# A change to a kernel

A Trainium2 kernel in raw Bass. Each change is traced through the code before it is run; then its result is given, and at the end why.

## The inputs

From the reference program:

~~~python
D_MODEL = 1024
BATCH = 1
SEQ = 256
DEPTH = 2
N_A = DEPTH // 2
N_B = DEPTH - N_A
CONV_WIDTH = 31
N_HEADS = 8
HEAD_DIM = 64
V_DIM = 2 * HEAD_DIM
QK_WIDTH = 2 * N_HEADS * HEAD_DIM
V_WIDTH = N_HEADS * V_DIM
N_BUCKETS = 32
MAX_DISTANCE = 128
Q_BLOCK = 128
N_EXPERTS = 16
N_GROUPS = 4
EXPERTS_PER_GROUP = N_EXPERTS // N_GROUPS
TOP_K = 2
D_EXPERT = 512
ALPHA = (2.0 * DEPTH) ** 0.25
BETA = (8.0 * DEPTH) ** -0.25
LN_EPS = 1e-5
DEPTH_2 = 1
ATTN_HEADS = 8
ATTN_KV_GROUPS = 2
IDX_HEADS = 4
IDX_DIM = 64
TOPK_MAX = 256
NUM_BUCKETS = 32
HGRN_HEADS = 4
HGRN_DIM = 128
HGRN_CHUNK = 64
CONV_W = 512
CONV_K = 3
D_FF = 4 * D_MODEL
ATTN_W = ATTN_HEADS * HEAD_DIM
KV_W = ATTN_KV_GROUPS * HEAD_DIM
HGRN_W = HGRN_HEADS * HGRN_DIM
N_BRANCH = 3
EPS = 1e-6
SPLITS = (ATTN_W, KV_W, KV_W,
          IDX_HEADS * IDX_DIM, IDX_DIM, IDX_HEADS,
          HGRN_W, HGRN_W, HGRN_W, HGRN_W,
          CONV_W, CONV_W, CONV_W,
          N_BRANCH * D_MODEL)
def setup_inputs(seed=0):
    out = dict(first_inputs(seed))
    for name, value in second_inputs(seed + 1).items():
        if name != "x":
            out[name + "_2"] = value
    return out
def setup_inputs(seed=0):
    import zlib
    import numpy as np
    out = dict(_drawn_inputs(seed))
    spreads = {}
    factors = {'b_subln_g': 2.743,
     'q_norm_g_2': 8.0,
     'k_norm_g_2': 8.0,
     'hgrn_norm_g_2': 8.0,
     'ln_mlp_g_2': 3.355}
    for name, (base, spread) in spreads.items():
        noise = np.random.default_rng([zlib.crc32(name.encode()), seed]).standard_normal(out[name].shape)
        drawn = base * np.exp(spread * noise) if base else spread * noise
        out[name] = __import__('jax').numpy.asarray(drawn.astype(out[name].dtype))
    for name, factor in factors.items():
        out[name] = (out[name] * factor).astype(out[name].dtype)
    return out
~~~

## The kernel

This version passes the check below. Parts that the changes do not touch are left out, as marked.

~~~python
from contextlib import ExitStack
import math
import concourse.bass as bass
from concourse import mybir
F32 = mybir.dt.float32
F32R = mybir.dt.float32r
I32 = mybir.dt.int32
ALU = mybir.AluOpType
ACT = mybir.ActivationFunctionType
AX = mybir.AxisListType.X
P = 128
D = 1024
T = 256
NT = T // P
KD = D // P
HALF = 512
RING = 3
# ... lines 18 to 25 stand in the diff
EXPERTS = 16
GROUPS = 4
PER_GROUP = EXPERTS // GROUPS
PAIRS = EXPERTS // 2
CAP = 64
ROUNDS = T // CAP
MOE_RING = (0, 1, 3, 4, 2, 5, 6, 7)
MOE_FIRST = ((0, 5, 6, 7, 1, 4, 2, 3), (4, 5, 6, 7, 0, 1, 2, 3))
ALPHA = (2.0 * LAYERS) ** 0.25
# ... lines 35 to 41 left out
HH = 4
# ... lines 43 to 47 left out
           6: ("gates", 5)}
C_AQ, C_AK, C_IQ, C_IK, C_HQ, C_HF, C_HI, C_HG, C_CB, C_CC, C_CH, C_GATES = (
    0, 512, 768, 1024, 1092, 1604, 2116, 2628, 3140, 3652, 4164, 4676)
IKW = C_HQ - C_IK
# ... lines 52 to 57 stand in the diff
        def sb(name, shape, dt=F32):
            return ctx.enter_context(nc.sbuf_tensor(name, shape, dt))
        sems = {}
        def sem(name):
            if name not in sems:
                sems[name] = ctx.enter_context(nc.semaphore(name))
            return sems[name]
        ring = sb("ring", [P, RING, BLK])
# ... lines 66 to 68 left out
        for i in range(2):
            with nc.sbuf_tensor(f"rows{i}", [P, 2, D], F32) as gains:
                rows.append(gains)
            mhT = sb(f"mhT{i}", [P, 2, 4, T])
            mhT_hi.append(mhT[:, 0, :, :])
            mhT_lo.append(mhT[:, 1, :, :])
        ident = sb("ident", [P, P])
        ones = sb("ones", [P, P])
        mean_w = sb("mean_w", [P, P])
        earlier = sb("earlier", [P, P])
# ... lines 79 to 85 stand in the diff
        eps_rms = sb("eps_rms", [P, 1])
        lam = sb("lam", [P, 8])
        subg = sb("subg", [P, VD])
        qg = sb("qg", [P, HD])
        kg = sb("kg", [P, HD])
        hng = sb("hng", [P, VD])
        tables = sb("tables", [33, 2 * HEADS])
        stats = sb("stats", [P, NT, 2, 6])
# ... lines 94 to 102 left out
        x_hi = sb("x_hi", [P, KD, T])
        x_lo = sb("x_lo", [P, KD, T])
        slots = [ring[:, i, :] for i in range(RING)] + [wslots[:, i, :] for i in range(2)]
        slots += [arena[:, i * BLK:(i + 1) * BLK] for i in range(3)]
        def carve(start):
            at = [start]
            def take(*shape):
                n = math.prod(shape)
                view = arena[:, at[0]:at[0] + n]
                at[0] += n
                assert at[0] <= ARENA, at[0]
                names = "abc"[:len(shape)]
                if len(shape) > 1:
                    view = view.rearrange(f"p ({' '.join(names)}) -> p {' '.join(names)}",
                                          **dict(zip(names, shape)))
                return view
# ... lines 119 to 140 stand in the diff
        sel_u = take(2, NT, P)
        sel_T = take(2, T)
        beats = take(NG, PER_GROUP, PER_GROUP)
        ties = take(NG, PER_GROUP, PER_GROUP)
        router_x = carve(take.at[0])(KD, T)
# ... lines 146 to 150 left out
        take = carve(0)
# ... lines 152 to 162 left out
        take = carve(0)
# ... lines 164 to 208 left out
        take = carve(0)
# ... lines 210 to 212 left out
        def tiny(*shape):
            n = math.prod(shape)
            v = small[:, at[0]:at[0] + n]
            at[0] += n
            assert at[0] <= small.shape[1], at[0]
            if len(shape) > 1:
                names = "abcd"[:len(shape)]
                v = v.rearrange(f"p ({' '.join(names)}) -> p {' '.join(names)}", **dict(zip(names, shape)))
            return v
# ... lines 222 to 243 left out
        qkms = tiny(NT, 10)
        qkstd = tiny(NT, 10)
        aneg = tiny(2, 2)
        asum = tiny(NT, HEADS)
        ainv = tiny(NT, HEADS)
        top8 = tiny(8)
        iws = tiny(NT, IDX_HEADS)
        hms = tiny(NT, HH)
        hstd = tiny(NT, HH)
        one1 = tiny(1)
        mark = tiny(1)
        over_any = [sb(f"over_any{l}", [1, 1], I32) for l in range(LAYERS)]
        lines = nc.dram_tensor("bias_lines", (2 * HEADS, BIAS_LINE), F32, kind="Internal")
        biases = nc.dram_tensor("biases", (P, 2, HEADS * T), F32, kind="Internal")
        banks = [ctx.enter_context(nc.psum_tensor(f"bank{i}", [P, HALF], F32)) for i in range(8)]
        bank_ready = [sem(f"bank{i}_ready") for i in range(8)]
        bank_free = [sem(f"bank{i}_free") for i in range(8)]
        uses, count = {}, [0] * 8
        def use(label, b):
            uses[label] = (b, count[b], 0)
            count[b] += 1
# ... lines 265 to 277 left out
        def bank(label):
            return banks[uses[label][0]]
        def claim(pe, label, i=0):
            if uses[label][1] or uses[label][2]:
                pe.wait_ge(bank_free[uses[label][0]], nth(label, i))
        def ready(eng, label, i=0):
            eng.wait_ge(bank_ready[uses[label][0]], nth(label, i) + 1)
        def freed(eng, label, i=0):
            eng.wait_ge(bank_free[uses[label][0]], nth(label, i) + 1)
        def full(ins, label):
            ins.then_inc(bank_ready[uses[label][0]], 1)
        def free(ins, label):
            ins.then_inc(bank_free[uses[label][0]], 1)
# ... lines 291 to 313 left out
        def use_scatter(l, u):
            for t in range(NT):
                for h in range(2):
                    use(("sc", l, u, t, h), 4 + h)
        lin = [0]
        def use_lin(label):
            use(label, lin[0] % 4)
# ... lines 321 to 342 stand in the diff
        use_transposes("ln0")
        use_moe(0)
        use_transposes("ln1")
        for n in range(KD):
            use_lin(("k", n))
        for n in range(KD):
            use_lin(("q", n))
        for half in range(2):
# ... lines 351 to 359 left out
        for half in range(2):
# ... lines 361 to 423 left out
        def add(label, src, cols, read, per=0, slot=None):
            if slot is None:
                slot = dense_n[0] % RING
                dense_n[0] += 1
            blocks[label] = dict(slot=slot, turn=slot_n[slot], before=held[slot], src=src, cols=cols, read=read, per=per)
            slot_n[slot] += 1
            held[slot] = (label, 0)
            order.append(label)
# ... lines 432 to 435 left out
        def wide(w, c0, n):
            return w[:, c0:c0 + n].rearrange("(k p) n -> p k n", p=P)
        def deep(w):
            return w.rearrange("(k p) n -> p k n", p=P)
# ... lines 440 to 446 stand in the diff
        def expert_rows(l, kind):
            return a[f"moe_w_{kind}"][l].rearrange("e (k p) n -> p e k n", p=P)
        def add_moe(l):
            for n, (kind, e) in enumerate(MOE_BLOCKS):
                read = ("y", l, e // 2, 1) if kind == "down" else (kind, l, e // 2)
                add((kind, l, e), expert_rows(l, kind)[:, e, :, :], D if kind == "down" else HALF, read,
# ... lines 453 to 456 left out
        for half in range(2):
            add(("k", half), wide(wkv, half * HALF, HALF), HALF, ("k", 4 * half + 3))
        for half in range(2):
            add(("q", half), wide(wq, half * HALF, HALF), HALF, ("q", 4 * half + 3))
        for half in range(2):
            add(("v", half), wide(wkv, D + half * HALF, HALF), HALF, ("v", half, NT - 1))
        for half in range(2):
# ... lines 464 to 472 left out
        for name, c0 in (("cc", C_CC), ("ch", C_CH), ("cb", C_CB)):
# ... lines 474 to 481 left out
        MLP_ORDER = [("mu", 0), ("mu", 1), ("md", 0), ("md", 1)]
        mlp_slots = [(dense_n[0] + m) % RING for m in (0, 1, 0, 2)]
        for (kind, j), where in zip(MLP_ORDER, mlp_slots):
# ... lines 485 to 496 left out
        def nth_split(label, i=0):
# ... lines 498 to 520 left out
        def low(eng, ops, label, hb, i=0):
            eng.wait_ge(hi_made[hb], nth_split(label, i) + 1)
            first, later = split_before[label]
            if hb == 0 and first is not None:
                eng.wait_ge(lo0_read, nth_split(label, i))
            elif first is not None:
                if isinstance(i, int) and i == 0:
                    multiplied(eng, *first)
                elif later is not None:
                    multiplied(eng, later, i - 1)
                else:
                    multiplied(eng, first[0], i)
            ops.tensor_tensor(part(w_lo, label, hb).bitcast(F32R), ring_half(label, hb), part(w_hi, label, hb),
                              ALU.subtract).then_inc(lo_made[hb], 1)
# ... lines 535 to 538 left out
        def landed(pe, label, i=0):
            b = blocks[label]
            pe.wait_ge(slot_landed[b["slot"]], 16 * (b["turn"] + 1) + 16 * b["per"] * i)
        def was_read(eng, label, i=0):
# ... lines 543 to 563 left out
        def _(sp):
# ... lines 565 to 576 left out
            def experts(l):
                first = [(MOE_BLOCKS[n][0], l, MOE_BLOCKS[n][1]) for n in MOE_FIRST[l]]
# ... lines 579 to 595 left out
                def over_loads(r, u, n):
                    for kind in ("gate", "up", "down"):
                        for half in range(2):
                            src = expert_rows(l, kind)[:, bass.ds(2 * u + half, 1), :, :].rearrange("p e k n -> p (e k) n")
                            sp.dma_start(over_block(kind, half), src).then_inc(sem(f"over_loads{l}"), 16)
# ... lines 601 to 615 left out
            def load_mlp(m, i):
                kind, j = MLP_ORDER[m]
                if kind == "mu":
                    src = wmu[:, :, bass.ds(i * 2 + j, 1), :].rearrange("p k j n -> p k (j n)")
                else:
                    src = wmd[:, bass.ds(i * 2 + j, 1), :, :].rearrange("p j k n -> p (j k) n")
# ... lines 622 to 634 left out
        def _(pool):
            g = nc.gpsimd
            g.memset(ident[:], 0.0).then_inc(sem("c0"), 1)
            g.memset(ones[:], 1.0).then_inc(sem("c0"), 1)
            g.memset(mean_w[:], 1.0 / D).then_inc(sem("consts"), 1)
            g.memset(eps_ln[:], LN_EPS).then_inc(sem("consts"), 1)
            g.memset(one1, 1.0).then_inc(sem("consts"), 1)
            g.memset(eps_rms[:], RMS_EPS).then_inc(sem("consts"), 1)
            pool.wait_ge(sem("c0"), 2)
            g.affine_select(out=ident[:], in_=ident[:], compare_op=ALU.not_equal, fill=1.0, base=0,
                            pattern=[[-1, P]], channel_multiplier=1).then_inc(sem("ident"), 1)
            def par(dst, src, name):
                pool.dma_start(dst, src).then_inc(sem(name), 16)
# ... lines 648 to 663 left out
            g.memset(hpad[:, :, 0:CONV - 1], 0.0).then_inc(sem("hpad0"), 1)
# ... lines 665 to 673 left out
            for n, b in enumerate(LEVELS):
                m = blockmask[:, n, :].rearrange("p (c b) -> p c b", b=b)
                src = ones[:].rearrange("p (c b) -> p c b", b=b)
# ... lines 677 to 695 left out
                    load_rows(n + 2)
            def load_rows(n):
                l = n // 2
                gsrc, bsrc = (a["ln_mix_g"], a["ln_mix_b"]) if n % 2 == 0 else (a["ln_ffn_g"], a["ln_ffn_b"])
# ... lines 700 to 711 stand in the diff
            for table in range(2):
                pool.dma_start(shifted[:, table, :].rearrange("p (h k) -> p h k", h=HEADS),
                               bass.AP(lines, table * HEADS * BIAS_LINE, [[1, P], [BIAS_LINE, HEADS], [1, T]]))\
                    .then_inc(sem("shifted"), 16)
            for q in range(4):
                freed(pool, ("bias", 1, q))
# ... lines 718 to 735 left out
            for label in ("ch", "cb", "hg", *[("gates", j) for j in range(6)], ("out", 0)):
                for hb in range(2):
                    low(pool, g, label, hb)
        @blk.scalar
        def _(act):
            s = nc.scalar
            def par(dst, src, name):
# ... lines 743 to 749 stand in the diff
                if gain is None:
                    return copy(dst, src)
                if shift is None:
                    return s.activation(dst, src, ACT.Copy, scale=pcol[:, gain + c:gain + c + 1])
                return s.activation(dst, src, ACT.Identity, scale=pcol[:, gain + c:gain + c + 1],
                                    bias=pcol[:, shift + c:shift + c + 1])
# ... lines 756 to 761 left out
            def high_T(name, gain=None, shift=None):
                for b in range(4):
                    ready(act, (name, b))
                    for c in (2 * b, 2 * b + 1):
                        last = scaled(x_hi[:, c, :].bitcast(F32R), bank((name, b))[:, c % 2 * T:c % 2 * T + T], c, gain,
                                      shift)
                    last.then_inc(sem("x_hi"), 1)
            def high(label, hb, i=0):
                if hb == 0:
                    landed(act, label, i)
                if splits[label] != (0, 0):
                    act.wait_ge(hi_read[hb], nth_split(label, i))
                copy(part(w_hi, label, hb).bitcast(F32R), ring_half(label, hb)).then_inc(hi_made[hb], 1)
            def highs(label, i=0):
                for hb in range(2):
                    high(label, hb, i)
            def std(n, eps):
# ... lines 779 to 862 stand in the diff
                def gathered(u, b):
                    ready(act, ("xg", l, u, b))
                    free(copy(xg[u % 2][:, 4 * b:4 * b + 4, :], bank(("xg", l, u, b))[:].rearrange("p (c n) -> p c n", c=4)),
                         ("xg", l, u, b))
# ... lines 867 to 880 left out
                def over_copies(r, u, n):
# ... lines 882 to 890 left out
                    s.activation(sg[:, 0, :], banks[0][:], ACT.Silu).then_inc(sem(f"over_copies{l}"), 1)
                    act.wait_ge(sem(f"over_products{l}"), 5 * n - 2)
                    copy(hxT[:, 0, :, :], banks[7][:].rearrange("p (j n) -> p j n", j=4)).then_inc(sem(f"over_copies{l}"), 1)
# ... lines 894 to 924 left out
            def weights(u):
# ... lines 926 to 928 left out
                for m in range(2):
                    s.activation(prob[:, u % 2, m, 0:n], logit[:, u % 2, m, 0:n], ACT.Exp,
                                 bias=dneg[:, u % 2, m:m + 1], accum_out=dsum[:, u % 2, m:m + 1])\
# ... lines 932 to 973 left out
            s.activation(qkstd, qkms, ACT.Sqrt, scale=1.0 / HD, bias=eps_rms[:]).then_inc(sem("qk_std"), 1)
# ... lines 975 to 996 left out
            s.activation(ez, ez, ACT.Exp, scale=-1.0).then_inc(sem("hz"), 1)
            act.wait_ge(sem("hz"), 2)
            s.activation(ez, ez, ACT.Ln, bias=one1[:]).then_inc(sem("hz"), 1)
            s.activation(kk, zf, ACT.Sigmoid, scale=-1.0).then_inc(sem("hk"), 1)
# ... lines 1001 to 1017 left out
            def weights2(qt, u):
# ... lines 1019 to 1021 left out
                for j in range(2):
                    s.activation(s2[:, u % 2, j, 0:n], s2[:, u % 2, j, 0:n], ACT.Exp,
                                 bias=aneg[:, u % 2, j:j + 1],
# ... lines 1025 to 1096 left out
        def _(pe):
            mm, tr = nc.tensor.matmul, nc.tensor.transpose
# ... lines 1099 to 1109 left out
            def split_product(label, units, w_moves, xh=x_hi, xl=x_lo, i=0, bias=None, start=True, stop=True,
                              between=None):
                rows_ = half_rows(label)
                for hb in range(2):
                    if hb and between is not None:
                        between()
                    pe.wait_ge(lo_made[hb], nth_split(label, i) + 1)
                    wide_ = dict(n=blocks[label]["cols"])
                    wh, wl = (part(w, label, hb).rearrange("p (k n) -> p k n", **wide_).bitcast(F32R) for w in (w_hi, w_lo))
                    for u, (use_, cols, xs, ws) in enumerate(units):
                        if hb == 0 and start:
                            claim(pe, use_, i)
                        for n, (x_, w_) in enumerate(((xh, wh), (xl, wh), (xh, wl))):
                            for k in range(rows_):
                                xk = x_[:, hb * rows_ + k, xs].bitcast(F32R)
                                wk = w_[:, k, ws]
                                still, moving = (xk, wk) if w_moves else (wk, xk)
                                last = mm(bank(use_)[:, 0:cols], still, moving, start=start and (hb, n, k) == (0, 0, 0),
                                          stop=stop and (hb, n, k) == (1, 2, rows_ - 1) and bias is None)
                            if n == 1 and u == len(units) - 1:
                                last.then_inc(hi_read[hb], 1)
                        if hb == 0 and u == len(units) - 1:
                            last.then_inc(lo0_read, 1)
                        if hb:
                            if bias is not None:
                                last = mm(bank(use_)[:, 0:cols], ones[0:1, :], bias, start=False, stop=True)
                            if blocks[label]["read"] != "md_read":
                                full(last, use_)
                            elif u == len(units) - 1:
                                last.then_inc(sem("md_read"), 1)
            def linear_tok(name, label, cols=HALF, bias=None, i=0, between=None):
                whole = name if isinstance(name, tuple) else (name,)
                split_product(label, [((*whole, t), cols, slice(t * P, (t + 1) * P), slice(0, cols)) for t in range(NT)],
                              True, i=i, bias=bias, between=between)
            def linear_T(name, label, n0=0):
                split_product(label, [((name, n0 + n), T, slice(0, T), slice(n * P, (n + 1) * P)) for n in range(4)],
                              False)
# ... lines 1147 to 1173 stand in the diff
                last = tr(bank("taps")[:, n * 124:(n + 1) * 124], wst[0:124, n, :], ident[0:124, 0:124])
            full(last, "taps")
            pe.wait_ge(sem("consts"), CONSTS)
            pe.wait_ge(sem("table_ahead"), 1)
# ... lines 1178 to 1227 stand in the diff
                have_T(name)
            def experts(l):
                n = f"ln{2 * l}"
                claim(pe, ("router", l))
                pe.wait_ge(sem("par_router"), 32)
                for t in range(NT):
                    for k in range(KD):
                        last = mm(bank(("router", l))[:, t * EXPERTS:(t + 1) * EXPERTS], router_x[:, k, t * P:(t + 1) * P],
# ... lines 1236 to 1524 left out
            def mlp(i, first=False, last_=False):
# ... lines 1526 to 1534 left out
                for j in range(2):
                    for t in range(NT):
                        freed(pe, ("mT", j, t), i)
                    split_product(("md", j), [(("md", t, h), HALF, slice(t * P, (t + 1) * P), slice(h * HALF, (h + 1) * HALF))
                                              for t in range(NT) for h in range(2)], True, mhT_hi[j], mhT_lo[j], i,
                                  start=first and j == 0, stop=last_ and j == 1,
                                  between=None if j else lambda: hidden_T(1))
# ... lines 1542 to 1546 left out
        def _(dve):
            v = nc.vector
            chain = [0]
            def link(ins):
                chain[0] += 1
                ins.then_inc(sem("dve_chain"), 1)
                dve.wait_ge(sem("dve_chain"), chain[0])
            def lows(label, i=0):
                for hb in range(2):
                    low(dve, v, label, hb, i)
# ... lines 1557 to 1565 left out
            def low_T(name, gain=None, shift=None):
                for b in range(4):
                    low_Ts[0] += 1
                    dve.wait_ge(sem("x_hi"), low_Ts[0])
# ... lines 1570 to 1582 left out
                    else:
                        for c in (2 * b, 2 * b + 1):
                            last = v.scalar_tensor_tensor(x_lo[:, c, :].bitcast(F32R),
                                                          bank((name, b))[:, c % 2 * T:c % 2 * T + T],
                                                          pcol[:, gain + c:gain + c + 1], x_hi[:, c, :],
                                                          ALU.mult, ALU.subtract)
                    free(last, (name, b))
            def bcast(x, *shape):
# ... lines 1591 to 1633 stand in the diff
            dve.wait_ge(sem("conv_over"), 1)
            lows(("pw2", 1))
            for half in range(2):
                for t in range(NT):
                    ready(dve, ("pw2", half, t))
                    r = res[:, t, half * HALF:(half + 1) * HALF]
                    free(v.tensor_tensor(r, r, bank(("pw2", half, t))[:], ALU.add), ("pw2", half, t))
            def layer_norm(n):
                for t in range(NT):
                    for h in range(2):
                        ins = v.bn_stats(stats[:, t, h, :], res[:, t, h * HALF:(h + 1) * HALF])
# ... lines 1645 to 1657 left out
            def experts(l):
# ... lines 1659 to 1716 left out
                def scattered(u):
                    for t in range(NT):
                        for h in range(2):
# ... lines 1720 to 1722 left out
                            if u == 0:
                                ins = v.scalar_tensor_tensor(res[:, t, cols], xtok[:, t, cols], ALPHA, b, ALU.mult, ALU.add)
                            else:
                                ins = v.tensor_tensor(res[:, t, cols], res[:, t, cols], b, ALU.add)
# ... lines 1727 to 1808 left out
            def difference(u):
# ... lines 1810 to 1817 left out
                v.scalar_tensor_tensor(diffp[:, u % 2, 0:n], prob[:, u % 2, 0, 0:n], dinv[:, u % 2, 0:1],
                                       prob[:, u % 2, 1, 0:n], ALU.mult, ALU.subtract).then_inc(sem("diffp"), 1)
# ... lines 1820 to 1880 left out
            for t in range(NT):
# ... lines 1882 to 1886 left out
                ins = v.tensor_reduce(qkms[:, t, 8:10], asq[:, 0:P].rearrange("p (h d) -> p h d", h=2), AX, ALU.add)
                if t == 0:
                    link(ins)
            ins.then_inc(sem("qk_ms"), 1)
# ... lines 1891 to 1893 left out
            for t in range(NT):
# ... lines 1895 to 1899 left out
                for twice in range(2):
                    ins = v.tensor_tensor(kd[:, t, :, twice * HD:(twice + 1) * HD], o, bcast(kg[:].unsqueeze(1), 2, HD),
                                          ALU.mult)
            ins.then_inc(sem("qk_norm"), 1)
# ... lines 1904 to 1919 left out
            for qt in range(NT):
# ... lines 1921 to 1925 left out
                for hh in range(1, IDX_HEADS):
                    ins = v.scalar_tensor_tensor(acc, relus[:, hh, 0:n], iws[:, qt, hh:hh + 1], acc, ALU.mult, ALU.add)
                    if hh < IDX_HEADS - 1:
                        link(ins)
                ins.then_inc(sem("isc"), 1)
# ... lines 1931 to 1946 left out
            for c in range(4):
                tap = [pcol[:, R_CW2 + j * 4 + c:R_CW2 + j * 4 + c + 1] for j in range(3)]
# ... lines 1949 to 1994 left out
            v.tensor_copy(mark, eps_ln[:]).then_inc(sem("hqk"), 1)
            def masked_in(n):
                for t in range(NT):
# ... lines 1998 to 2000 left out
                    src = bank(("lev", n, t))[:].rearrange("p (h t) -> p h t", h=HH)
                    free(v.tensor_tensor(attT[:, t] if n == 0 else masked, src, m, ALU.mult), ("lev", n, t))
                    freed(dve, ("lev", n, t))
                    if n:
                        ins = v.tensor_tensor(attT[:, t], attT[:, t], masked, ALU.add)
                        if n == len(LEVELS):
                            ins.then_inc(sem("att"), 1)
# ... lines 2008 to 2010 left out
            def decayed(n, b):
# ... lines 2012 to 2016 left out
                if b > CHUNK:
                    ins = v.tensor_copy(e_[:, :, half:], g_[:, :, half:])
                else:
                    ins = v.tensor_tensor(e_[:, :, half:], g_[:, :, half:], mid, ALU.subtract)
                ins.then_inc(sem("hdiff"), 1)
# ... lines 2022 to 2054 left out
            for br in range(3):
                for t in range(NT):
                    for h in range(2):
# ... lines 2058 to 2063 left out
                        if br:
                            freed(dve, ("branch", br, t, h))
                            ins = v.tensor_tensor(m, m, g_, ALU.add)
                            if (br, t, h) == (2, NT - 1, 1):
                                ins.then_inc(sem("mixed"), 1)
# ... lines 2069 to 2072 left out
            for h in range(2):
                if h:
                    low(dve, v, ("mu", 0), 0, 0)
                for t in range(NT):
# ... lines 2077 to 2079 left out
                    if h:
                        freed(dve, ("out", h, t))
                        v.tensor_copy(mark, eps_ln[:]).then_inc(sem("mixed_in"), 1)
# ... lines 2083 to 2112 left out
            for t in range(NT):
# ... lines 2114 to 2116 left out
                ins.then_inc(sem("result"), 1)
# ... lines 2118 to 2147 left out
~~~

## The check

Each version is built for the chip and then run in the instruction-level simulator with its race detector on. The run must end, and the outputs must be finite and agree with the reference within bounds. A version can fail by a data race, a semaphore race, a deadlock, NaN or inf, wrong values, a read of memory that it has not written, or a refusal by the build. The simulator fills memory that was never written with NaN and refuses most reads of bytes that still belong to an earlier tile.

## Change 1, to the kernel above

~~~diff
--- before.py
+++ after.py
@@ -18,8 +18,11 @@
 BLK = 4096
 LAYERS = 2
 CONV = 31
-DVE_CHUNKS = ((0, 1, 2, 3),)
-PE_CHUNKS = (4, 5, 6, 7)
+PE_CHUNKS = (5, 6, 7)
+DIAGS = 6
+TAPS_AHEAD = 10
+DVE_TAPS = 5 * CONV
+FOUR_DONE = 4 * CONV + CONV - TAPS_AHEAD
 HEADS = 8
 HD = 64
 VD = 128
@@ -52,6 +55,8 @@
 R_CLG, R_CLB, R_BDW, R_MIXG, R_MIXB, R_FFNG, R_FFNB, R_MIX2, R_MLP2, R_CW2 = (
     0, 8, 16, 24, 40, 56, 72, 88, 96, 104)
 R_ROWS = 116
+R_B1 = R_ROWS
+B1_ROWS = 16
 def program(nc, a, out):
     ctx = ExitStack()
     with ctx:
@@ -79,7 +84,7 @@
         iota = sb("iota", [P, CAP])
         lower_e = sb("lower_e", [P, PER_GROUP, PER_GROUP])
         first_g = sb("first_g", [P, GROUPS])
-        pcol = sb("pcol", [P, R_ROWS])
+        pcol = sb("pcol", [P, R_ROWS + B1_ROWS])
         rw = sb("rw", [P, KD, EXPERTS])
         rbias = sb("rbias", [P, EXPERTS])
         eps_ln = sb("eps_ln", [P, 1])
@@ -119,22 +124,21 @@
             take.at = at
             return take
         take = carve(0)
-        glu = take(NT, D)
-        gate_in = take(2, HALF)
-        b1row = take(2 * D)
-        diag = take(len(PE_CHUNKS), P)
+        sig = take(4, T)
+        diag = take(DIAGS, P)
         b2row = take(D)
         hpad = take(KD, CONV - 1 + T)
         conv = take(KD, T)
-        squares = carve(0)(KD, T)
+        squares = take(KD, T)
         cstd = take(2, T)
         wst = take(2, P)
         onehot = take(BIAS_LINE)
+        params = take(2, P)
+        wdw = take(CONV * KD)
+        take = carve(3 * BLK)
         line = take(BIAS_LINE)
         shifted = take(2, HEADS * T)
         reverse = take(P)
-        params = take(P)
-        wdw = take(CONV * KD)
         lamb = take(4, HD)
         NG = NT * GROUPS
         take = carve(3 * BLK)
@@ -321,22 +325,20 @@
             lin[0] += 1
         use_transposes("x")
         for half in range(2):
-            for kind in ("a", "g"):
-                for t in range(NT):
-                    use_lin(("pw1", kind, half, t))
-            if half == 0:
-                use("params", 6)
-                use("taps", 7)
-                use("line", 5)
-            for b in range(2):
-                use(("glu", half, b), 4 + b)
+            for b, kind in ((0, "a"), (4, "g")):
+                if (half, kind) == (0, "g"):
+                    use("params", 4)
+                    use("taps", 5)
+                    use("line", 6)
+                for n in range(4):
+                    use(("pw1", kind, half, n), b + n)
         for n, c in enumerate(PE_CHUNKS):
             use(("tap", c), 4 + n)
+        use("conv_mean", 0)
+        use("conv_var", 1)
         for table in range(2):
             for q in range(4):
                 use(("bias", table, q), 4 + q)
-        use_lin("conv_mean")
-        use_lin("conv_var")
         for half in range(2):
             for t in range(NT):
                 use_lin(("pw2", half, t))
@@ -440,7 +442,7 @@
         w1 = a["a_w_pw1"][0]
         for half in range(2):
             for k, kind in enumerate(("a", "g")):
-                add(("pw1", kind, half), wide(w1, k * D + half * HALF, HALF), HALF, ("pw1", kind, half, NT - 1))
+                add(("pw1", kind, half), wide(w1, k * D + half * HALF, HALF), HALF, ("pw1", kind, half, 3))
         for half in range(2):
             add(("pw2", half), wide(a["a_w_pw2"][0], half * HALF, HALF), HALF, ("pw2", half, NT - 1))
         MOE_BLOCKS = [(kind, 2 * u + half) for u in range(PAIRS) for kind in ("gate", "up", "down") for half in range(2)]
@@ -700,12 +702,6 @@
                 for k, src in enumerate((gsrc, bsrc)):
                     pool.dma_start(rows[n % 2][:, k, :], src[l:l + 1, :].broadcast_to([P, D]))\
                         .then_inc(sem(f"rows{n}"), 16)
-            for half in range(2):
-                for t in range(NT):
-                    freed(pool, ("pw1", "a", half, t))
-                    freed(pool, ("pw1", "g", half, t))
-                    x = glu[:, t, half * HALF:(half + 1) * HALF]
-                    g.tensor_tensor(x, x, gate_in[:, t, :], ALU.mult).then_inc(sem("glu"), 1)
             load_rows(0)
             load_rows(1)
             pool.wait_ge(sem("lines"), 16)
@@ -743,7 +739,6 @@
                 act.dma_start(dst, src).then_inc(sem(name), 16)
             def chunks(v):
                 return v.rearrange("l (c p) -> (l c) p", p=P)
-            par(b1row[0:1, :], a["a_b_pw1"], "par_b1")
             def copy(dst, src):
                 return s.activation(dst, src, ACT.Copy)
             def scaled(dst, src, c, gain, shift):
@@ -779,84 +774,90 @@
                 for t in range(NT):
                     act.wait_ge(sem(f"{n}_var"), t + 1)
                     s.activation(rstd[:, t, 0:1], mv[:, t, 1:2], ACT.Sqrt, bias=eps[:]).then_inc(sem(f"{n}_std"), 1)
-            high_T("x")
-            highs(("pw1", "a", 0))
             for r0, src in ((R_CLG, a["a_ln_g"]), (R_CLB, a["a_ln_b"]), (R_BDW, a["a_b_dw"]),
                             (R_MIXG, a["ln_mix_g"]), (R_MIXB, a["ln_mix_b"]), (R_FFNG, a["ln_ffn_g"]),
                             (R_FFNB, a["ln_ffn_b"]), (R_MIX2, a["ln_mix_g_2"]), (R_MLP2, a["ln_mlp_g_2"]),
                             (R_CW2, a["conv_w_2"][0])):
                 src = chunks(src)
-                par(params[r0:r0 + src.shape[0], :], src, "par_rows")
+                par(params[r0:r0 + src.shape[0], 0, :], src, "par_rows")
+            par(params[0:B1_ROWS, 1, :], chunks(a["a_b_pw1"]), "par_rows")
             taps = a["a_w_dw"][0].rearrange("j (c p) -> (j c) p", p=P)
             for n in range(2):
                 par(wst[0:124, n, :], taps[n * 124:(n + 1) * 124, :], "par_taps")
+            high_T("x")
+            highs(("pw1", "a", 0))
             highs(("pw1", "g", 0))
-            for half in range(2):
-                for t in range(NT):
-                    ready(act, ("pw1", "a", half, t))
-                    free(copy(glu[:, t, half * HALF:(half + 1) * HALF], bank(("pw1", "a", half, t))[:]),
-                         ("pw1", "a", half, t))
-                if half == 0:
-                    highs(("pw1", "a", 1))
-                for t in range(NT):
-                    ready(act, ("pw1", "g", half, t))
+            ready(act, "params")
+            free(copy(pcol[:], bank("params")[:, 0:R_ROWS + B1_ROWS]), "params")
+            ready(act, "taps")
+            free(copy(wdw[:], bank("taps")[:, 0:CONV * KD]), "taps")
+            ready(act, "line")
+            free(copy(line[0:2 * HEADS, :], bank("line")[0:2 * HEADS, :]), "line")
+            freed(act, "line")
+            act.dma_start(lines.ap(), line[0:2 * HEADS, :]).then_inc(sem("lines"), 16)
+            highs(("pw1", "a", 1))
+            freed(act, "params")
+            freed(act, "taps")
+            act.wait_ge(sem("ident"), 1)
+            def gate(half):
+                for n in range(4):
+                    c = R_B1 + KD + 4 * half + n
+                    ready(act, ("pw1", "g", half, n))
                     if half:
-                        act.wait_ge(sem("glu"), NT)
-                    free(s.activation(gate_in[:, t, :], bank(("pw1", "g", half, t))[:], ACT.Sigmoid),
-                         ("pw1", "g", half, t))
-                if half == 0:
-                    ready(act, "params")
-                    free(copy(pcol[:], bank("params")[:, 0:R_ROWS]), "params")
-                    ready(act, "taps")
-                    free(copy(wdw[:], bank("taps")[:, 0:CONV * KD]), "taps")
-                    ready(act, "line")
-                    free(copy(line[0:2 * HEADS, :], bank("line")[0:2 * HEADS, :]), "line")
-                    freed(act, "line")
-                    act.dma_start(lines.ap(), line[0:2 * HEADS, :]).then_inc(sem("lines"), 16)
-                    act.wait_ge(sem("hpad0"), 1)
-                    highs(("pw1", "g", 1))
-                for b in range(1 + half):
-                    ready(act, ("glu", half, b))
-                    for j in range(2):
-                        last = copy(hpad[:, 4 * half + 2 * b + j, CONV - 1:], bank(("glu", half, b))[:, j * T:(j + 1) * T])
-                    free(last, ("glu", half, b))
-            def diagonals(j, first=False):
-                for n, c in enumerate(PE_CHUNKS):
-                    if not first:
-                        act.wait_ge(sem(f"diag{n}_read"), j)
-                    s.activation(diag[:, n, :], ident[:], ACT.Copy, scale=wdw[:, bass.ds(j * KD + c, 1)])\
-                     .then_inc(sem(f"diag{n}"), 1)
-            freed(act, "taps")
-            freed(act, "params")
-            act.wait_ge(sem("ident"), 1)
-            diagonals(0, first=True)
-            with act.Fori(1, CONV) as j:
-                diagonals(j)
-            for c in PE_CHUNKS:
+                        freed(act, ("pw1", "a", 0, n))
+                    free(s.activation(sig[:, n, :], bank(("pw1", "g", half, n))[:, 0:T], ACT.Sigmoid,
+                                      bias=pcol[:, c:c + 1]), ("pw1", "g", half, n))
+            def diagonal(i):
+                k, j = i // CONV, i % CONV
+                c = PE_CHUNKS[k]
+                if i >= DIAGS:
+                    read = i - DIAGS
+                    if read % CONV == CONV - 1:
+                        ready(act, ("tap", PE_CHUNKS[read // CONV]))
+                    else:
+                        act.wait_ge(sem("diag_read"), read + 1 - read // CONV)
+                s.activation(diag[:, i % DIAGS, :], ident[:], ACT.Copy, scale=wdw[:, j * KD + c:j * KD + c + 1])\
+                 .then_inc(sem("diag"), 1)
+            def tapped(c):
                 ready(act, ("tap", c))
                 free(s.activation(conv[:, c, :], bank(("tap", c))[:, 0:T], ACT.Identity,
                                   bias=pcol[:, R_BDW + c:R_BDW + c + 1]), ("tap", c))
+            gate(0)
+            for i in range(DIAGS):
+                diagonal(i)
+            highs(("pw1", "g", 1))
+            high(("pw2", 0), 0)
+            gate(1)
+            for i in range(DIAGS, len(PE_CHUNKS) * CONV):
+                diagonal(i)
+                if i == 2 * DIAGS:
+                    high(("pw2", 0), 1)
+                if i % CONV == DIAGS and i > CONV:
+                    tapped(PE_CHUNKS[i // CONV - 1])
+            tapped(PE_CHUNKS[-1])
+            s.activation(one1[:], one1[:], ACT.Sqrt).then_inc(sem("sqrt_ahead"), 1)
             def biases_by_query(table):
                 for q in range(4):
                     ready(act, ("bias", table, q))
                     free(copy(shifted[:, table, q * HALF:(q + 1) * HALF], bank(("bias", table, q))[:]),
                          ("bias", table, q))
-            highs(("pw2", 0))
-            freed(act, "conv_mean")
-            s.activation(squares, conv, ACT.Square).then_inc(sem("conv_sq"), 1)
-            biases_by_query(0)
+            for q in range(4):
+                act.wait_ge(sem("conv_centred"), q + 1)
+                s.activation(squares[:, 2 * q:2 * q + 2, :], conv[:, 2 * q:2 * q + 2, :], ACT.Square)\
+                 .then_inc(sem("conv_sq"), 1)
             ready(act, "conv_var")
             free(s.activation(cstd[:, 0, :], bank("conv_var")[:, 0:T], ACT.Sqrt, bias=eps_ln[:]), "conv_var")
-            act.wait_ge(sem("conv_normal"), 1)
-            for c in range(KD):
-                s.activation(conv[:, c, :], conv[:, c, :], ACT.Silu, scale=pcol[:, R_CLG + c:R_CLG + c + 1],
-                             bias=pcol[:, R_CLB + c:R_CLB + c + 1]).then_inc(sem("conv_silu"), 1)
-            for h in range(2):
-                act.wait_ge(sem("conv_silu"), KD // 2 * (h + 1))
-                c = slice(KD // 2 * h, KD // 2 * (h + 1))
+            for q in range(4):
+                act.wait_ge(sem("conv_normal"), q + 1)
+                for c in (2 * q, 2 * q + 1):
+                    s.activation(conv[:, c, :], conv[:, c, :], ACT.Silu, scale=pcol[:, R_CLG + c:R_CLG + c + 1],
+                                 bias=pcol[:, R_CLB + c:R_CLB + c + 1]).then_inc(sem("conv_silu"), 1)
+                act.wait_ge(sem("conv_silu"), 2 * q + 2)
+                c = slice(2 * q, 2 * q + 2)
                 copy(x_hi[:, c, :].bitcast(F32R), conv[:, c, :]).then_inc(sem("conv_hi"), 1)
+            biases_by_query(0)
+            highs(("pw2", 1))
             biases_by_query(1)
-            highs(("pw2", 1))
             def experts(l):
                 ready(act, ("router", l))
                 free(s.activation(aff, bank(("router", l))[:, 0:NT * EXPERTS], ACT.Sigmoid), ("router", l))
@@ -1147,27 +1148,17 @@
             pe.wait_ge(sem("ident"), 1)
             pe.wait_ge(sem("x_in"), 16)
             transposes("x", xtok)
-            def glu_T(half):
-                pe.wait_ge(sem("glu"), (half + 1) * NT)
-                for b in range(2):
-                    claim(pe, ("glu", half, b))
-                    for j in range(2):
-                        c = 4 * half + 2 * b + j
-                        for t in range(NT):
-                            last = tr(bank(("glu", half, b))[:, j * T + t * P:j * T + (t + 1) * P],
-                                      glu[:, t, c * P:(c + 1) * P], ident[:])
-                    full(last, ("glu", half, b))
             def pw1(kind, half):
-                c0 = (D if kind == "g" else 0) + half * HALF
-                linear_tok(("pw1", kind, half), ("pw1", kind, half), bias=b1row[0:1, c0:c0 + HALF])
+                split_product(("pw1", kind, half),
+                              [(("pw1", kind, half, n), T, slice(0, T), slice(n * P, (n + 1) * P)) for n in range(4)],
+                              False)
             have_T("x")
             pe.wait_ge(sem("c0"), 2)
-            pe.wait_ge(sem("par_b1"), 16)
             pw1("a", 0)
-            pw1("g", 0)
-            pe.wait_ge(sem("par_rows"), 16 * 10)
+            pe.wait_ge(sem("par_rows"), 16 * 11)
             claim(pe, "params")
-            full(tr(bank("params")[:, 0:R_ROWS], params[0:R_ROWS, :], ident[0:R_ROWS, 0:R_ROWS]), "params")
+            tr(bank("params")[:, 0:R_ROWS], params[0:R_ROWS, 0, :], ident[0:R_ROWS, 0:R_ROWS])
+            full(tr(bank("params")[:, R_B1:R_B1 + B1_ROWS], params[0:B1_ROWS, 1, :], ident[0:B1_ROWS, 0:B1_ROWS]), "params")
             pe.wait_ge(sem("par_taps"), 16 * 2)
             claim(pe, "taps")
             for n in range(2):
@@ -1178,50 +1169,53 @@
             pe.wait_ge(sem("par_tables"), 16 * 3)
             claim(pe, "line")
             full(mm(bank("line")[0:2 * HEADS, :], tables[:], onehot[0:33, :], start=True, stop=True), "line")
+            pw1("g", 0)
             pw1("a", 1)
-            glu_T(0)
             pw1("g", 1)
-            glu_T(1)
-            def taps(j, start=False, stop=False):
-                for n, c in enumerate(PE_CHUNKS):
-                    pe.wait_ge(sem(f"diag{n}"), j + 1)
-                    ins = mm(bank(("tap", c))[:, 0:T], diag[:, n, :], hpad[:, c, bass.ds(j, T)], start=start, stop=stop)
-                    if stop:
+            for k, c in enumerate(PE_CHUNKS):
+                freed(pe, ("pw1", "a", 1, c - 4))
+                claim(pe, ("tap", c))
+                for j in range(CONV):
+                    i = k * CONV + j
+                    pe.wait_ge(sem("diag"), i + 1)
+                    ins = mm(bank(("tap", c))[:, 0:T], diag[:, i % DIAGS, :], hpad[:, c, j:j + T], start=j == 0,
+                             stop=j == CONV - 1)
+                    if j == CONV - 1:
                         full(ins, ("tap", c))
                     else:
-                        ins.then_inc(sem(f"diag{n}_read"), 1)
-            for b in range(2):
-                freed(pe, ("glu", 1, b))
-            for c in PE_CHUNKS:
-                claim(pe, ("tap", c))
-            taps(0, start=True)
-            with pe.Fori(1, CONV - 1) as j:
-                taps(j)
-            taps(CONV - 1, stop=True)
-            for n, group in enumerate(DVE_CHUNKS):
-                pe.wait_ge(sem(f"conv{n}"), CONV * len(group))
-            for c in PE_CHUNKS:
-                freed(pe, ("tap", c))
-            def over_channels(name, src):
-                claim(pe, name)
-                for k in range(KD):
-                    last = mm(bank(name)[:, 0:T], mean_w[:], src[:, k, :], start=k == 0, stop=k == KD - 1)
-                full(last, name)
+                        ins.then_inc(sem("diag_read"), 1)
+            def over_channels(name, src, channels, first=False, last_=False):
+                for k in channels:
+                    ins = mm(bank(name)[:, 0:T], mean_w[:], src[:, k, :], start=first and k == channels[0],
+                             stop=last_ and k == channels[-1])
+                if last_:
+                    full(ins, name)
             def bias_lines(table):
                 for q in range(4):
                     claim(pe, ("bias", table, q))
                     full(mm(bank(("bias", table, q))[:], reverse, shifted[:, table, q * HALF:(q + 1) * HALF],
                             start=True, stop=True), ("bias", table, q))
-            over_channels("conv_mean", conv)
+            claim(pe, "conv_mean")
+            for c in (5, 6):
+                freed(pe, ("tap", c))
+            over_channels("conv_mean", conv, (5, 6), first=True)
+            pe.wait_ge(sem("conv_tap"), FOUR_DONE)
+            over_channels("conv_mean", conv, (0, 1, 2, 3))
+            freed(pe, ("tap", 7))
+            over_channels("conv_mean", conv, (7,))
+            pe.wait_ge(sem("conv_tap"), DVE_TAPS)
+            over_channels("conv_mean", conv, (4,), last_=True)
+            claim(pe, "conv_var")
+            for q in range(4):
+                pe.wait_ge(sem("conv_sq"), q + 1)
+                over_channels("conv_var", squares, (2 * q, 2 * q + 1), first=q == 0, last_=q == 3)
             pe.wait_ge(sem("reverse"), 2)
             pe.wait_ge(sem("shifted"), 32)
             bias_lines(0)
-            pe.wait_ge(sem("conv_sq"), 1)
-            over_channels("conv_var", squares)
+            pe.wait_ge(sem("conv_lo"), 2)
+            linear_tok(("pw2", 0), ("pw2", 0), between=lambda: pe.wait_ge(sem("conv_lo"), 4))
             bias_lines(1)
-            pe.wait_ge(sem("conv_lo"), 4)
-            for half in range(2):
-                linear_tok(("pw2", half), ("pw2", half))
+            linear_tok(("pw2", 1), ("pw2", 1))
             def norm_T(name):
                 pe.wait_ge(sem(f"{name}_xhat"), NT)
                 transposes(name, res)
@@ -1591,43 +1585,63 @@
                 return x.broadcast_to([P, *shape])
             v.memset(tables[32:33, :], MASKED).then_inc(sem("table_ahead"), 1)
             low_T("x")
-            for half in range(2):
-                for kind in ("a", "g"):
-                    lows(("pw1", kind, half))
-            ready(dve, ("glu", 0, 1))
+            for label in (("pw1", "a", 0), ("pw1", "g", 0), ("pw1", "a", 1)):
+                lows(label)
+            def glu(half, n):
+                c = 4 * half + n
+                ready(dve, ("pw1", "a", half, n))
+                freed(dve, ("pw1", "g", half, n))
+                free(v.scalar_tensor_tensor(hpad[:, c, CONV - 1:], bank(("pw1", "a", half, n))[:, 0:T],
+                                            pcol[:, R_B1 + c:R_B1 + c + 1], sig[:, n, :], ALU.add, ALU.mult),
+                     ("pw1", "a", half, n))
+            tapped, before = [0], {}
+            def tap(c, j):
+                if j == 0:
+                    freed(dve, ("pw1", "a", c // 4, c % 4))
+                    ins = v.tensor_scalar(conv[:, c, :], hpad[:, c, 0:T], wdw[:, c:c + 1], pcol[:, R_BDW + c:R_BDW + c + 1],
+                                          ALU.mult, ALU.add)
+                else:
+                    dve.wait_ge(sem("conv_tap"), before[c])
+                    ins = v.scalar_tensor_tensor(conv[:, c, :], hpad[:, c, j:j + T], wdw[:, j * KD + c:j * KD + c + 1],
+                                                 conv[:, c, :], ALU.mult, ALU.add)
+                ins.then_inc(sem("conv_tap"), 1)
+                tapped[0] += 1
+                before[c] = tapped[0]
             dve.wait_ge(sem("hpad0"), 1)
-            for j in range(2):
-                last = v.tensor_copy(hpad[:, 2 + j, CONV - 1:], bank(("glu", 0, 1))[:, j * T:(j + 1) * T])
-            free(last, ("glu", 0, 1))
-            freed(dve, "params")
-            freed(dve, "taps")
-            for n, group in enumerate(DVE_CHUNKS):
-                for b in range(2):
-                    freed(dve, ("glu", n, b))
-                for c in group:
-                    v.tensor_scalar(conv[:, c, :], hpad[:, c, 0:T], wdw[:, c:c + 1], pcol[:, R_BDW + c:R_BDW + c + 1],
-                                    ALU.mult, ALU.add).then_inc(sem(f"conv{n}"), 1)
-                with dve.Fori(1, CONV) as j:
-                    for k, c in enumerate(group):
-                        dve.wait_ge(sem(f"conv{n}"), (j - 1) * len(group) + k + 1)
-                        v.scalar_tensor_tensor(conv[:, c, :], hpad[:, c, bass.ds(j, T)], wdw[:, bass.ds(j * KD + c, 1)],
-                                               conv[:, c, :], ALU.mult, ALU.add).then_inc(sem(f"conv{n}"), 1)
-            lows(("pw2", 0))
+            for n in range(4):
+                glu(0, n)
+            for j in range(TAPS_AHEAD):
+                if j == 4:
+                    low(dve, v, ("pw1", "g", 1), 0)
+                if j == 6:
+                    low(dve, v, ("pw1", "g", 1), 1)
+                for c in range(4):
+                    tap(c, j)
+            for n in (1, 2, 3, 0):
+                glu(1, n)
+            for j in range(TAPS_AHEAD, CONV):
+                for c in range(4):
+                    tap(c, j)
+                tap(4, j - TAPS_AHEAD)
+            for j in range(CONV - TAPS_AHEAD, CONV):
+                tap(4, j)
             ready(dve, "conv_mean")
-            for n, group in enumerate(DVE_CHUNKS):
-                dve.wait_ge(sem(f"conv{n}"), CONV * len(group))
-            for c in PE_CHUNKS:
-                freed(dve, ("tap", c))
-            free(v.tensor_tensor(conv, conv, bcast(bank("conv_mean")[:, 0:T].unsqueeze(1), KD, T), ALU.subtract),
-                 "conv_mean")
+            for q in range(4):
+                x = conv[:, 2 * q:2 * q + 2, :]
+                ins = v.tensor_tensor(x, x, bcast(bank("conv_mean")[:, 0:T].unsqueeze(1), 2, T), ALU.subtract)
+                ins.then_inc(sem("conv_centred"), 1)
+            low(dve, v, ("pw2", 0), 0)
             freed(dve, "conv_var")
             link(v.reciprocal(cstd[:, 1, :], cstd[:, 0, :]))
-            v.tensor_tensor(conv, conv, bcast(cstd[:, 1:2, :], KD, T), ALU.mult).then_inc(sem("conv_normal"), 1)
-            for h in range(2):
-                dve.wait_ge(sem("conv_hi"), h + 1)
-                for c in (4 * h, 4 * h + 2):
-                    v.tensor_tensor(x_lo[:, c:c + 2, :].bitcast(F32R), conv[:, c:c + 2, :], x_hi[:, c:c + 2, :],
-                                    ALU.subtract).then_inc(sem("conv_lo"), 1)
+            for q in range(4):
+                x = conv[:, 2 * q:2 * q + 2, :]
+                v.tensor_tensor(x, x, bcast(cstd[:, 1:2, :], 2, T), ALU.mult).then_inc(sem("conv_normal"), 1)
+            low(dve, v, ("pw2", 0), 1)
+            for q in range(4):
+                dve.wait_ge(sem("conv_hi"), q + 1)
+                x = slice(2 * q, 2 * q + 2)
+                v.tensor_tensor(x_lo[:, x, :].bitcast(F32R), conv[:, x, :], x_hi[:, x, :], ALU.subtract)\
+                 .then_inc(sem("conv_lo"), 1)
             dve.wait_ge(sem("par_b2"), 16)
             v.scalar_tensor_tensor(res[:], xtok[:], ALPHA, bcast(b2row.unsqueeze(1), NT, D), ALU.mult, ALU.add)\
                 .then_inc(sem("conv_over"), 1)
~~~

### Trace

1. Hunks in order.
- Constants: PE_CHUNKS (5,6,7), DIAGS 6, TAPS_AHEAD 10, FOUR_DONE 145, DVE_TAPS 155.
- `pcol` grows to 132 columns, with the pw1 bias at R_B1 = 116.
- Arena: `sig` and `diag` replace glu/gate_in/b1row. `squares` gets its own room. `params` is (2, P), and `line`/`shifted`/`reverse` move to 3*BLK.
- Bank plan: pw1 "a" on banks 0-3, "g" on 4-7. params/taps/line use 4/5/6, conv_mean 0, conv_var 1.
- Block read label becomes (…, 3).
- Pool loses the glu multiply.
- ACT gets `gate`, `diagonal`, `tapped`, squares by quarter, and Silu by quarter.
- PE gets pw1 transposed, unrolled taps, and split mean/var sums.
- DVE gets `glu`, `tap`, a quartered centring and normalising, and lows moved.

2. Arena sums in floats: sig 1024, diag 768, b2row 1024, hpad 8*286 = 2288, conv 2048, squares 2048, cstd 512, wst 256, params 256, wdw 248. That is 10472 plus one BIAS_LINE. `onehot` feeds a matmul into one 512-column bank, so the total stays at or below 10984 < 12288. No overlap with the carve at 3*BLK.

3. Does pcol hold all columns before use? PE transposes 116 rows into columns 0-115 and 16 rows into 116-131 of bank 4. It waits for par_rows 176, which is 10 + 1 DMAs of 16. ACT copies 132 columns. `gate` follows `freed(act, "params")`. DVE's `glu` waits `freed(dve, ("pw1","g",half,n))`, which ACT increments after its own wait on the copy. The pcol read is ordered. The same chain covers wdw.

4. First-half order. PE runs a0, then params/taps/line, then g0 with claims on banks 4-6 that ACT's three copies satisfy. ACT's copies follow `highs(g,0)`, which needs only the a0 products. ACT's `highs(a,1)` needs hi_read from g0, and DVE's `lows(a,1)` needs lo0_read and the g0 products. PE a1 claims bank n after `glu(0,n)`, which needs `gate(0)`, and that comes after `highs(a,1)`. No cycle here.

5. Second half. ACT issues diagonals 0-5, then `highs(g,1)`, which needs the a1 products. DVE's lows for g1 sit at j = 4 and j = 6 of the ahead taps. PE g1 then claims 4-7, freed by gate(0). `gate(1)` overwrites sig[n] only after `freed(act, ("pw1","a",0,n))`, so `glu(0,n)` has read it. `glu(1,n)` follows the g1 free. These close on their waits.

6. Diagonals. i = 6 reuses slot 0: read = 0, waits diag_read >= 1. i = 36: read = 30, the last tap of chunk 5, so it waits for the tap bank. i = 37: read = 31, waits 31+1-1 = 31, and increments so far are 30 + 1 = 31, right. At i = 37 `tapped(5)` runs, at i = 68 `tapped(6)`, and after the loop `tapped(7)`. PE for chunk 6 goes on to bank 5 without needing bank 4. The last one, i = 92, has read = 86: waits 87-2 = 85, which is 30+30+25. Right.

7. DVE taps. Ahead: 4*10 = 40 increments. The loop of 21 trips adds 5 each: 145 = FOUR_DONE, and the last for chunks 0-3 is number 144. Ten more give 155 = DVE_TAPS. Each tap waits `before[c]`, the count at its predecessor. Chunk 4 starts after `freed(dve, ("pw1","a",1,0))`. The increments all come from one in-order engine.

8. Mean. PE claims bank 0 (last used by pw1 a1 n=0, freed by `glu(1,0)`), sums 5,6, then 0-3, 7, 4, with start on 5 and stop on 4. All eight channels are covered once. DVE centres after `ready(dve, "conv_mean")`, by which time PE has read every chunk; PE had itself waited for the ACT writes of 5-7. Bank 0 is then read by four subtractions.

9. Who frees conv_mean? The removed code was `free(v.tensor_tensor(conv, conv, …), "conv_mean")`. The new loop has only `ins.then_inc(sem("conv_centred"), 1)`, followed by `low(dve, v, ("pw2", 0), 0)`. No printed line of ACT or PE frees this label, and ACT's `freed(act, "conv_mean")` is gone too. So bank_free[0] gains nothing for this use, although `use("conv_mean", 0)` raised count[0] by one.

10. Does anybody wait for it? `claim` does `pe.wait_ge(bank_free[...], nth(label, i))`, where uses[label] records the count of prior uses. Let conv_mean be use number c of bank 0. Frees up to then total c. After it come four `use_lin(("pw2", half, t))`, on lin[0] % 4, so the four labels cover banks 0-3 once each, whatever lin[0] starts at. The one on bank 0 has number c+1 and PE waits for bank_free[0] >= c+1, with c frees made. The later freers of bank 0 all depend on this very matmul being issued. The body of `nth` is left out, but `freed` waits nth + 1 for the label's own free, which fixes nth as the number of earlier frees.

11. Is conv_var the same? ACT's Sqrt is wrapped in `free(…, "conv_var")`, so bank 1 balances. Bank 0 alone is short.

12. Places reached before that claim. Squares by quarter wait conv_centred q+1; PE waits conv_sq q+1; cstd is ordered by `freed(dve, "conv_var")`. Normalising overwrites conv after the squares were read, since conv_var was complete. Silu waits conv_normal q+1, the hi copy waits conv_silu 2q+2, DVE's lo waits conv_hi q+1. PE waits conv_lo 2 for half 0 (chunks 0-3), 4 for half 1. All close. The Sqrt on `one1` leaves 1.0 and follows ACT's wait for "line", which PE produced after `consts`.

13. Bias banks 4-7: claims follow the tap frees for 4-6 and the g1 free for bank 7. ACT copies them after the conv_hi work, and PE's second round waits for those. No block there.

14. Weighing: races examined before the pw2 claim all closed. The missing free of conv_mean leaves PE waiting on bank 0 in one of the four pw2 products on every schedule, after which DVE's `ready` on that product and everything later stands still. The forecast is a hang.

Verdict before the run: it deadlocks (chance of passing: 3 in 100).

### Result

The version deadlocked.

~~~text
DeadlockException: Deadlock detected!
simulate(): machine quiescent with 49 timeline(s) still parked — deadlock:
  core 0 I-2576: parked on SemWait { wait: SyncWait { sync_type: semaphore, id: 108, ant_name: Some("bank0_free"), wait_mode: sem_ge_imm, wait_value: Some(3), wait_reg: None }, receive_overhead_ns: 29 }
[cut]
~~~

## Trying a fix

Steps 9 and 10 name the fault. `bank0_free` at least 3 is the claim of `("pw2", 0, 0)`: two pw1 frees came, `conv_mean`'s never did. The fourth subtraction must free it; handing its increment to the bank avoids a second one. The cut message shows one waiter.

~~~diff
--- before.py
+++ after.py
@@ -843,5 +843,8 @@
                          ("bias", table, q))
             for q in range(4):
-                act.wait_ge(sem("conv_centred"), q + 1)
+                if q == 3:
+                    freed(act, "conv_mean")
+                else:
+                    act.wait_ge(sem("conv_centred"), q + 1)
                 s.activation(squares[:, 2 * q:2 * q + 2, :], conv[:, 2 * q:2 * q + 2, :], ACT.Square)\
                  .then_inc(sem("conv_sq"), 1)
@@ -1630,5 +1633,8 @@
                 x = conv[:, 2 * q:2 * q + 2, :]
                 ins = v.tensor_tensor(x, x, bcast(bank("conv_mean")[:, 0:T].unsqueeze(1), 2, T), ALU.subtract)
-                ins.then_inc(sem("conv_centred"), 1)
+                if q == 3:
+                    free(ins, "conv_mean")
+                else:
+                    ins.then_inc(sem("conv_centred"), 1)
             low(dve, v, ("pw2", 0), 0)
             freed(dve, "conv_var")
~~~

The last subtraction raises `bank0_free` to 3, after the three earlier reads in DVE order, so PE's claim passes. ACT's fourth square waits for that same count, and no printed waiter needs a fourth `conv_centred`. The next free of bank 0 follows that square through `conv_var` and `conv_lo`. No space is added. What remains is a fault behind the hang, in the bias tables or later shared arena, where lines are left out. Chance of passing: 82 in 100.

The patched version passed the check.

The patched version passed, so the wait on bank 0 is met and nothing behind it stopped the check; it was not run on a chip. The patch cures the fault: the fourth subtraction supplies the missing increment, and ACT's fourth square waits for it. No overlap is given up; `conv_centred` now ends at 3. Naming `("pw2", 0, 0)` assumed that the left-out `use_transposes` leaves bank 0 and `lin` alone.

## Why change 1 failed

The rule is in the kernel's own bookkeeping: `use` does `count[b] += 1`, and a later `claim` waits on `bank_free` for one increment per earlier use. Before the change, one `free(v.tensor_tensor(...), "conv_mean")` both read the bank and paid for its use. A chip would hang as well: the Trainium skill's "Debugging Trainium Hangs" lists unsatisfiable semaphore waits as a cause.

The trace in hindsight. The forecast was right. Steps 9 and 10 decided it. Recounted and sound: 10472 floats, 176, 31 at i = 37, 85 at i = 92, 145 and 155. Step 12 claims too much with "leaves 1.0": the Trainium skill's "ScalarE: Activation LUTs" measures Sqrt up to 58 ULP off in [1,2), so exactly 1.0 is unsupported. It also skips the later `bias=one1[:]` read, and no printed wait uses `sqrt_ahead`. The patched version keeps that in-place Sqrt and passed, so the check accepts it, which does not show an exact 1.0. Step 1 counts `diag` among the replacements, but the layout before the change already had it, with four blocks instead of six. Step 10 rested on the left-out `nth`, inferred from `freed`, and the message bears it out. Step 14 places DVE's stop at its `ready` on the blocked product. With `lin` starting at 0 and no other printed `use_lin` before pw2, that product is `("pw2", 0, 0)`, and DVE is then held before any pw2 `ready`, in `lows(("pw2", 1))`; the forecast does not depend on this.

To carry over. When one instruction that carried a bank's `free` is split into several, check that exactly one increment for each use of that label remains and comes after the last read, then count frees against the next claim of the same bank.
